# A change to a kernel

A Trainium2 kernel in raw Bass. Each change is traced through the code before it is run; then its result is given, and at the end why.

## The inputs

From the reference program:

~~~python
D_MODEL = 2048
BATCH = 1
SEQ = 256
DEPTH = 1
MEM_LEN = 256
RWKV_HEADS = 16
RWKV_HEAD_DIM = 64
RWKV_WIDTH = RWKV_HEADS * RWKV_HEAD_DIM
ATT_Q_HEADS = 16
ATT_KV_HEADS = 4
ATT_HEAD_DIM = 64
ATT_WIDTH = ATT_Q_HEADS * ATT_HEAD_DIM
ATT_KV_WIDTH = ATT_KV_HEADS * ATT_HEAD_DIM
MIX_WIDTH = RWKV_WIDTH + ATT_WIDTH
WINDOW = 128
BLOCK = 128
DECAY_RANK = 96
ICLR_RANK = 96
VRES_RANK = 64
GATE_RANK = 256
GN_EPS = 64e-5
RWKV_COLS = 3 * RWKV_WIDTH + 2 * DECAY_RANK + 2 * ICLR_RANK + GATE_RANK
IN_COLS = RWKV_COLS + ATT_WIDTH + 2 * ATT_KV_WIDTH
N_BUCKETS = 32
MAX_DISTANCE = 128
XATT_HEADS = 4
XATT_HEAD_DIM = 128
XATT_WIDTH = XATT_HEADS * XATT_HEAD_DIM
N_GROUPS = 4
EXPERTS_PER_GROUP = 8
TOP_K = 2
D_EXPERT = 512
EPS = 1e-6
NEG_INF = -1e30
kernel_name = "hymba_rwkv7_swa_hmoe_encoder"
~~~

The reference program's inputs, by name, type and shape:

~~~text
x: float32 [1, 256, 2048]
mem: float32 [1, 256, 2048]
w_in: float32 [1, 2048, 5248]
shift_prev: float32 [1, 3712]
shift_next: float32 [1, 3712]
decay_w0: float32 [1, 2, 1024]
decay_w2: float32 [1, 2, 96, 1024]
iclr_a0: float32 [1, 2, 1024]
iclr_a2: float32 [1, 2, 96, 1024]
gate_w2: float32 [1, 256, 1024]
vres_v0: float32 [0, 1024]
vres_w1: float32 [0, 1024, 64]
vres_w2: float32 [0, 64, 1024]
k_k: float32 [1, 1024]
k_a: float32 [1, 1024]
r_k: float32 [1, 1024]
ln_x_gain: float32 [1, 1024]
ln_x_bias: float32 [1, 1024]
att_sink: float32 [1, 16]
att_out_gain: float32 [1, 1024]
rel_bias_table: float32 [32, 16]
w_out: float32 [1, 2048, 2048]
norm_mix: float32 [1, 2048]
norm_xatt: float32 [1, 2048]
mem_norm: float32 [1, 2048]
xatt_wq: float32 [1, 2048, 512]
xatt_wk: float32 [1, 2048, 512]
xatt_wv: float32 [1, 2048, 512]
xatt_wo: float32 [1, 512, 2048]
norm_moe: float32 [1, 2048]
router_coarse_w: float32 [1, 2048, 4]
router_coarse_b: float32 [1, 4]
router_fine_w: float32 [1, 2048, 32]
router_fine_b: float32 [1, 4, 8]
expert_w_gate: float32 [1, 4, 8, 2048, 512]
expert_w_up: float32 [1, 4, 8, 2048, 512]
expert_w_down: float32 [1, 4, 8, 512, 2048]
final_norm: float32 [2048]
~~~

## The kernel

This version passes the check below. Parts that the changes do not touch are left out, as marked.

~~~python
import math
from contextlib import ExitStack
import numpy as np
import concourse.bass as bass
from concourse import mybir
F32 = mybir.dt.float32
I32 = mybir.dt.int32
ALU = mybir.AluOpType
ACT = mybir.ActivationFunctionType
AX = mybir.AxisListType
ds = bass.ds
P = 128
D, T, TB = 2048, 256, 2
# ... lines 14 to 17 left out
CH = 64
NCH = T // CH
AH = 16
BAND = 3 * P
XH, XD = 4, 128
NE, NG, EPG, F = 32, 4, 8, 512
# ... lines 24 to 29 left out
ID, BO, MK, SM, SU, ON, IO, TV, LT, HB, TH, IC = 0, 128, 256, 512, 768, 896, 1024, 1088, 1092, 1156, 1157, 1161
# ... lines 31 to 62 left out
class Chain:
    def __init__(self, eng, sem):
        self.eng, self.sem, self.base, self.n = eng, sem, 0, 0
    def add(self, ins):
        ins.then_inc(self.sem, 1)
        self.n += 1
    def sync(self):
        self.eng.wait_ge(self.sem, self.base + self.n)
    def link(self, ins):
        self.add(ins)
        self.sync()
    def enter(self, i, per):
        self.before = self.base + self.n
# ... lines 76 to 83 left out
def encoder(nc, a, out):
    with ExitStack() as ctx:
# ... lines 86 to 89 left out
        ring = sb("ring", [P, 3, SLOT])
# ... lines 91 to 95 left out
        aa = rest[:, 24 * T:40 * T].rearrange("p (z c t) -> p z c t", z=2, t=T)
# ... lines 97 to 105 left out
        ps = ctx.enter_context(nc.psum_tensor("ps", [P, 8, 512], F32))
        ident = cst[:, ID:ID + P]
# ... lines 108 to 143 left out
        GG = early[:, 0:2048].rearrange("p (g e i m t) -> p g e i m t", g=4, e=2, i=2, m=2)
        GB, GK = GG[:, :, :, 0], GG[:, :, :, 1]
        XB = early[:, 2048:3072].rearrange("p (g e n) -> p g e n", g=4, e=2)
        X = early[:, 3072:4096].rearrange("p (g m e n) -> p g m e n", g=4, m=2, e=2)
        PRN = [early[:, o:o + 1536].rearrange("p (g e k n) -> p g e k n", g=4, e=2, k=3) for o in (4096, 5632)]
        TT = early[:, 7168:7424].rearrange("p (g n) -> p g n", g=4)
        AR = late[:, 0:1024].rearrange("p (z m t) -> p z m t", z=2, m=2)
        BT = late[:, 1024:1536].rearrange("p (z t) -> p z t", z=2)
        KT = late[:, 1536:2048].rearrange("p (z t) -> p z t", z=2)
        BKh = late[:, 2048:3072].rearrange("p (m z t) -> p m z t", m=2, z=2)
        NB = late[:, 3072:4608].rearrange("p (g n) -> p g n", g=4)
# ... lines 155 to 223 left out
        ya_tr ya_ev rw_sq rw_n2 rw_bonus_in rw_bon rw_q rw_exp rw_prep rw_n2e rw_y0e rw_gram rw_mask rw_gnow rw_v0 rw_sums rw_pv rw_kv rw_x0
        rw_x0ev rw_pt rw_pte rw_rh rw_tte rw_r1 rw_xf rw_xe rw_y0 rw_s rw_se rw_ys rw_yp
# ... lines 226 to 228 left out
        S = {n: sem(n) for n in names}
# ... lines 230 to 408 left out
        def _(pool):
# ... lines 410 to 435 left out
            for n in range(4 * CT):
                pool.wait_ge(S["rw_mask"], n + 1)
                pool.tensor_tensor(PRN[1][:, n % 4, :, 1, :], GB[:, n % 4, :, 0, :], eye, ALU.add).then_inc(S["rw_r1"], 1)
            pool.wait_ge(S["rw_tte"], 4 * CT)
# ... lines 440 to 453 left out
            pool.memset(xg, 0.0).then_inc(S["zeroed"], 1)
            pool.wait_ge(S["zeroed"], 5)
            pool.wait_ge(S["h_out"], 16 * TB)
            def gather():
                pool.indirect_dma_start(xg, None, h_dram.ap(), bass.IndirectOffsetOnAxis(sidx[:, 0:1], 0),
                                        bounds_check=T - 1, oob_is_err=False).then_inc(S["gathered"], 16)
            pool.wait_ge(S["r_cnt"], 1)
            pool.wait_ge(S["m_tr"], 1)
            gather()
            pool.wait_ge(S["r_cntv"], 1)
            blocks = pool.value_load(nblk[0:1, 0:1], min_val=1, max_val=T // CAP)
            with pool.Fori(0, blocks) as b:
                def following(duo, first=False):
                    pool.wait_ge(S["gathered"], 16 * duo + 16)
                    pool.sem_inc(S["pool_step"], 1)
                    pool.wait_ge(S["r_cnt"], duo + 2)
                    pool.wait_ge(S["m_tr"], 4 * duo + 5)
                    pool.sem_inc(S["pool_step"], 1)
                    if first:
                        pool.wait_ge(S["w_part"], 7 * b + 7)
                        pool.sem_inc(S["pool_step"], 1)
                        pool.memset(xg, 0.0).then_inc(S["zeroed"], 1)
                        pool.wait_ge(S["zeroed"], b + 6)
                        pool.sem_inc(S["pool_step"], 1)
                    gather()
                following(b * (NE // 2), first=True)
                with pool.Fori(1, NE // 2) as d:
                    following(b * (NE // 2) + d)
            pool.wait_ge(S["gathered"], blocks * (8 * NE) + 16)
        def stat(n, k):
            return st[:, n * 6 + 2 * k:n * 6 + 2 * k + 2]
        NORMS = [(tokA, tokB, tokB, hnT, P_MIX), (memtok, tokB, memtok, memT, P_MEM),
                 (tokA, tokB, tokB, hnT, P_XATT)]
        S_BANK = (4, 0)
        WO_BANK, TR_BANK = (0, 1, 2, 3, 4, 5, 0, 1), (0, 1, 2, 3, 4, 5, 2, 3)
        @block.scalar
        def _(act):
            ac = Chain(act, S["act_chain"])
            A = nc.scalar.activation
            act.dma_start(cst[:], a["cst"]).then_inc(S["cst_in"], 16)
            rows(act, 0)
            def log_and_exp():
                nc.scalar.add_instruction(mybir.InstLoadActFuncSet(name=nc.get_next_instruction_name(), act_func_set_id=LOG_EXP_SET))
            log_and_exp()
            eps = dprm[:, 38:39]
            def squares(n, ready, value):
                src, junk = NORMS[n][0], NORMS[n][1]
                act.wait_ge(ready, value)
                for b in range(TB):
                    A(junk[:, b, :], src[:, b, :], ACT.Square, accum_out=stat(n, 0)[:, b:b + 1]).then_inc(S["sq_done"], 1)
            def std(n, turn_, ready, value, width=D):
                act.wait_ge(S[ready], value)
                A(stat(n, 2), stat(n, 0), ACT.Ln, scale=1.0 / width, bias=eps).then_inc(S["ln_done"], 1)
                act.wait_ge(S["ln_done"], 2 + turn_)
                A(stat(n, 2), stat(n, 2), ACT.Exp, scale=-0.5).then_inc(S["std_done"], 1)
            def turned(n):
                dst, g = NORMS[n][3], NORMS[n][4]
                for k in range(2, KD, 4):
                    act.wait_ge(S["hn_tr"], KD // 2 * n + k // 2 + 1)
                    for c in (k, k + 1):
                        src = ps[:, k // 2, T * (c % 2):T * (c % 2) + T]
                        ins = A(dst[:, c, :], src, ACT.Copy, scale=prm[:, g + c:g + c + 1])
                    ins.then_inc(S["hn_ev_a"], 1)
            for b in range(TB):
                act.wait_ge(S[f"x_in{b}"], 16)
                A(tokB[:, b, :], tokA[:, b, :], ACT.Square, accum_out=stat(0, 0)[:, b:b + 1]).then_inc(S["sq_done"], 1)
                act.wait_ge(S["sq_done"], b + 1)
# ... lines 521 to 525 left out
            def tile_raw(m, n, rows_):
# ... lines 527 to 529 left out
                A(raw[0:rows_, n % 2, 1:T + 1], ps[0:rows_, m % 2, 0:T], ACT.Copy).then_inc(S["tile_ev"], 1)
            def lora_out(c):
                act.wait_ge(S["lora_mm"], c + 1)
                for z in range(2):
                    A(sw[:, z, c, :], ps[:, 2 + z, 0:T], ACT.Sigmoid, bias=prm[:, P_W0 + 8 * z + c:P_W0 + 8 * z + c + 1])
                    A(aa[:, z, c, :], ps[:, 4 + z, 0:T], ACT.Sigmoid, bias=prm[:, P_A0 + 8 * z + c:P_A0 + 8 * z + c + 1])
                A(gg[:, c, :], ps[:, 6, 0:T], ACT.Copy).then_inc(S["lora_ev"], 1)
# ... lines 537 to 543 left out
            for m in range(6, 18):
                act.wait_ge(S["tile_mm"], m)
                src = ps[:, (m - 1) % 2, 0:T]
                if m < 8:
                    A(kx[0:64, m - 6, 0, :], src[0:64], ACT.Copy)
                    A(kx[64:128, m - 6, 1, :], src[64:128], ACT.Copy).then_inc(S["tile_ev"], 1)
                elif m < 10:
                    A(vtok[:, m - 8, :], src, ACT.Copy).then_inc(S["tile_ev"], 1)
                else:
                    A(qT[:, m - 10, :], src, ACT.Copy).then_inc(S["tile_ev"], 1)
# ... lines 554 to 557 left out
            def pt_out(i):
# ... lines 559 to 561 left out
                A(probT[:, i % 2].rearrange("p e b q -> p (e b q)"), ps[:, 6 + i % 2, :], ACT.Copy).then_inc(S["pt_ev"], 1)
# ... lines 563 to 570 left out
            gam = exps[:, 0:8]
            def exponential(p, n, now=False):
                if n == 0:
                    act.wait_ge(S["rw_q"], p + 1)
                if n == 3 and not now:
                    act.wait_ge(S["rw_gnow"], p)
                if n == 0 and not now:
                    act.wait_ge(S["rw_prep"], p)
                if n in (3, 7):
                    q = slice(0, 3) if n == 3 else slice(5, 8)
                    A(gam[:, q], exps[:, 16:19] if n == 3 else exps[:, 28:31], ACT.Exp, scale=-C0).then_inc(S["rw_exp"], 1)
# ... lines 582 to 591 left out
                A(VAR, VAR, ACT.Ln).then_inc(S["rw_std"], 1)
                act.wait_ge(S["rw_std"], 2 * p + 1)
                A(VAR, VAR, ACT.Exp, scale=-0.5).then_inc(S["rw_std"], 1)
            for j in range(24):
                tile_raw(17 + j, 5 + j, P)
                if 1 <= j <= 16:
                    pt_out(j - 1)
                if j < 16:
                    exp_scores(j)
                if j == 17:
                    act.wait_ge(S["sc_sum"], 17)
                    A(skt, skt, ACT.Exp).then_inc(S["ya_sq"], 1)
                if j == 18:
                    act.wait_ge(S["ya_done"], 18)
                    for b in range(TB):
                        A(yajunk[:, b, :], ya[:, b, :], ACT.Square, accum_out=stat(4, 0)[:, b:b + 1]).then_inc(S["ya_sq"], 1)
                if j == 20:
                    for n in range(8):
                        exponential(0, n, now=True)
                    std(4, 1, "ya_sq", 3, C)
                if j == 21:
                    key_norm(0)
            for c in range(CT):
                act.wait_ge(S["ya_tr"], c // 2 * 2 + 2)
                A(yaT[:, c, :], ps[:, 2 + c // 2, T * (c % 2):T * (c % 2) + T], ACT.Copy,
                  scale=prm[:, P_AG + c:P_AG + c + 1]).then_inc(S["ya_ev"], 1)
            def pair_(p, first, last, next_):
                if first:
                    act.wait_ge(S["zeroed"], 4)
                    for n in range(8):
                        exponential(1, n)
# ... lines 623 to 631 stand in the diff
                        continue
                    act.wait_ge(S["rw_pt"], 24 * p + n + 1)
                    k = (slice(0, 3, 2), slice(0, 3), slice(0, 3), slice(0, 3), slice(1, 3), slice(1, 2))[l]
                    got = ps[:, 2 * g:2 * g + 2, 0:3 * CH].rearrange("p e (k n) -> p e k n", k=3)
# ... lines 636 to 641 stand in the diff
                      ACT.Copy).then_inc(S["rw_xe"], 1)
                for i in range(3):
                    for z in range(2):
                        act.wait_ge(S["rw_s"], 6 * p + 2 * i + z + 1)
                        A(SS[:, z, i % 2, :], ps[:, S_BANK[i % 2] + 2 * z, T:T + CH], ACT.Copy).then_inc(S["rw_se"], 1)
                if next_:
                    for n in range(8):
                        exponential(p + 2, n)
            pair_(0, True, False, True)
            with act.Fori(0, CT - 3) as i:
                pair_(i + 1, False, False, True)
            pair_(CT - 2, False, False, False)
            pair_(CT - 1, False, True, False)
            head_std(CT - 1)
            squares(1, S["mem_in"], 16)
            std(1, 2, "sq_done", 4)
            turned(1)
            squares(2, S["op_add"], 8)
            std(2, 3, "sq_done", 6)
            for f in range(4):
                act.wait_ge(S["xk_mm"], f + 1)
                A(kxT[:, f, :], ps[:, f, 0:T], ACT.Copy).then_inc(S["xk_ev"], 1)
            for b in range(TB):
                act.wait_ge(S["xk_mm"], 5 + b)
                A(vx[:, b, :], ps[:, 4 + b, :], ACT.Copy).then_inc(S["xk_ev"], 1)
            turned(2)
            def queries(f):
                act.wait_ge(S["xk_mm"], 7 + f)
                A(qxT[:, f, :], ps[:, f % 2, 0:T], ACT.Copy).then_inc(S["xk_ev"], 1)
            def exp_head(h):
                act.wait_ge(S["xs_max"], h + 1)
# ... lines 673 to 676 left out
            def head_turned(h):
                act.wait_ge(S["xs_tr"], h + 1)
                A(xpT[:, h].rearrange("p b t -> p (b t)"), ps[:, 4 + h % 2, :], ACT.Copy).then_inc(S["xs_trev"], 1)
            def head_out(h):
                act.wait_ge(S["xo_mm"], h + 1)
                A(oT[:, h, :], ps[:, 6 + h % 2, 0:T], ACT.Copy).then_inc(S["xo_ev"], 1)
# ... lines 683 to 699 left out
            def rows_turned(n, c0=0):
# ... lines 701 to 703 left out
                A(hnT[:, k:k + 4 - c0, P * b:P * b + P], src, ACT.Copy).then_inc(S["r_ev"], 1)
# ... lines 705 to 717 left out
            ac.link(A(rt[:, 100:108].rearrange("p (b n) -> p b n", b=2), rt[:, 100:108].rearrange("p (b n) -> p b n", b=2), ACT.Exp))
# ... lines 719 to 721 left out
            with act.Fori(0, blocks) as b:
# ... lines 723 to 725 left out
                def table(d):
                    duo = b * (NE // 2) + d
                    act.wait_ge(S["r_tab"], duo + 1)
                    for e in range(2):
                        for h in range(2):
                            ins = A(tab[CAP * h:CAP * h + CAP, ds(2 * d + e, 1)].rearrange("p o v -> p (o v)"),
                                    ps[CAP * e:CAP * e + CAP, 6, 3 * e:3 * e + 3], ACT.Copy)
                    ins.then_inc(S["r_tabok"], 1)
                def turned_rows(j, duo):
                    act.wait_ge(S["r_oht"], duo + 1)
                    act.wait_ge(S["comb"], 4 * j + 4)
                    for e in range(2):
                        for h in range(2):
                            ins = A(OHT[CAP * h:CAP * h + CAP, e], ps[CAP * e:CAP * e + CAP, 7, 0:T], ACT.Copy)
                    ins.then_inc(S["r_ohtok"], 1)
                def job(d, i, first=False, last=False):
# ... lines 742 to 747 left out
                    if i and not last:
# ... lines 749 to 755 left out
                    A(ysb[:, 0:F], ps[:, 4, :], ACT.Copy).then_inc(S["m_ya"], 1)
                    if last:
# ... lines 758 to 763 left out
                        A(ysb[:, F:2 * F], ps[:, 5, :], ACT.Copy).then_inc(S["m_yv"], 1)
# ... lines 765 to 772 left out
                job(NE // 2 - 1, 1, last=True)
# ... lines 774 to 786 left out
            def scaled(t, h):
                A(fin_part(t, h, 0), gained[:, t, F * h:F * h + F], ACT.Copy, scale=stat(5, 2)[:, t:t + 1]).then_inc(S["fin_a"], 1)
# ... lines 789 to 796 left out
        def _(dve):
# ... lines 798 to 831 left out
            dc.link(V.tensor_tensor(dprm[:, 0:30], prm[:, P_SP:P_SP + 30], prm[:, P_SN:P_SN + 30], ALU.add))
            dc.link(V.tensor_scalar(dprm[:, 0:30], dprm[:, 0:30], -1.0, 1.0, ALU.mult, ALU.add))
            dc.link(V.tensor_scalar(dprm[:, 30:38], prm[:, P_KA:P_KA + 8], -1.0, 1.0, ALU.mult, ALU.add))
            def shift(m, n, dst, col, rows_, scratch):
                dve.wait_ge(S["tile_ev"], m + 1)
                r, o = raw[0:rows_, n % 2], scratch[0:rows_, n % 2]
                dc.link(V.tensor_scalar(o, r[:, 1:T + 1], dprm[0:rows_, col:col + 1], None, ALU.mult))
                dc.link(V.scalar_tensor_tensor(o, r[:, 0:T], prm[0:rows_, P_SP + col:P_SP + col + 1], o, ALU.mult, ALU.add))
# ... lines 840 to 851 left out
            def biased(i):
# ... lines 853 to 861 left out
                last = BAND - 1 - (P if qb == 0 else 0)
                keys = slice(last, last - T if last >= T else None, -1)
# ... lines 864 to 866 left out
                dc.link(V.tensor_reduce(negm[:, qb, hs], pr, AX.X, ALU.max))
                dc.link(V.tensor_tensor(negm[:, qb, hs], negm[:, qb, hs], sinkb[:, hs], ALU.max))
# ... lines 869 to 883 left out
            dc.link(V.tensor_tensor(den, den, skt, ALU.add))
            dc.link(V.reciprocal(den, den))
# ... lines 886 to 889 left out
            gam, gam_now = exps[:, 0:8], exps[:, 8:16]
# ... lines 891 to 893 left out
            def tile_of(arr, p):
                return arr[:, ds(p, 1), :].rearrange("p o t -> p (o t)")
# ... lines 896 to 898 left out
            def keys(p):
                dc.link(V.tensor_scalar(ew[:, KKR], tile_of(rkv, p + 8), of(P_KK, p), None, ALU.mult))
                V.tensor_tensor(ew[:, SQ], ew[:, KKR], ew[:, KKR], ALU.mult).then_inc(S["rw_sq"], 1)
            def sums(p, z):
                dc.add(V.tensor_tensor_scan(ew[:, CS0 + z], cst[:, SM:SM + T], tile_of(sw[:, z], p), 0.0, ALU.mult, ALU.add))
# ... lines 904 to 911 left out
                    q = ew[:, (Q0, CS1)[z]].rearrange("p (c t) -> p c t", c=NCH)
                    dc.add(V.tensor_tensor(q, ew[:, CS0 + z].rearrange("p (c t) -> p c t", c=NCH), thb, ALU.subtract))
                dc.add(V.tensor_tensor(exps[:, 16:19], th[:, 0:3], th[:, 1:4], ALU.add))
                dc.add(V.tensor_tensor(exps[:, 28:31], th[:, 4:7], th[:, 5:8], ALU.add))
            def before(p):
                dc.sync()
                dc.add(V.tensor_tensor(ew[:, QA], ew[:, Q0], tile_of(sw[:, 0], p), ALU.subtract))
                V.tensor_tensor(ew[:, Q1], tile_of(sw[:, 1], p), ew[:, CS1], ALU.subtract).then_inc(S["rw_q"], 1)
            def scaled_keys(p, part):
                dc.sync()
                for z in range(2):
                    if part == 0:
                        dc.add(V.tensor_scalar(ew[:, KD0 + z], tile_of(aa[:, z], p), of(P_KA, p), dprm[:, ds(p + 30, 1)], ALU.mult, ALU.add))
                    else:
                        dc.add(V.tensor_tensor(ew[:, KD0 + z], ew[:, KD0 + z], tile_of(rkv, p + 8), ALU.mult))
            def bonus_terms(p):
                dc.sync()
                dc.link(V.tensor_tensor(ew[:, BON], ew[:, KD0], ew[:, KD1], ALU.add))
                V.scalar_tensor_tensor(ew[:, BON], ew[:, BON], of(P_RK, p), tile_of(rkv, p), ALU.mult, ALU.mult).then_inc(S["rw_bonus_in"], 1)
            def square_sums(src):
                V.tensor_scalar(ew[:, SQ], src, 1e-24, None, ALU.max).then_inc(S["rw_n2e"], 1)
            def bonus(p, src):
                dc.add(V.tensor_tensor(ew[:, BON], src, tile_of(rkv, p + 16), ALU.mult))
            def key_norms(p):
                dve.wait_ge(S["rw_nrm"], 2 * p + 2)
            def unit_keys():
                dc.sync()
                dc.add(V.tensor_tensor(ew[:, KKR], ew[:, KKR], ew[:, SQ], ALU.mult))
            def products_ar(p, z):
                dve.wait_ge(S["rw_exp"], 2 * p + z + 1)
                dc.sync()
                er, ea = (E_R0, E_A0) if z == 0 else (E_R1, E_A1)
                dc.add(V.scalar_tensor_tensor(AR[:, z, 0, :], ew[:, KKR], -1.0, ew[:, ea], ALU.mult, ALU.mult))
                dc.add(V.tensor_tensor(AR[:, z, 1, :], tile_of(rkv, p), ew[:, er], ALU.mult))
            def products_bk(p, z):
                eb = E_B0 if z == 0 else E_B1
                dc.add(V.tensor_tensor(BT[:, z, :], ew[:, KKR], ew[:, eb], ALU.mult))
                dc.link(V.tensor_tensor(KT[:, z, :], ew[:, KD0 + z], ew[:, eb], ALU.mult))
                dc.link(V.tensor_tensor(BT[:, z, :], BT[:, z, :], tile_of(aa[:, z], p), ALU.mult))
            def products_out(z, signal=True):
                gb = gam[:, 4 * z:4 * z + 4].unsqueeze(2).broadcast_to([P, NCH, CH])
                for m, src in ((0, BT), (1, KT)):
                    ins = V.tensor_tensor(BKh[:, m, z, :].rearrange("p (c t) -> p c t", c=NCH),
                                          src[:, z, :].rearrange("p (c t) -> p c t", c=NCH), gb, ALU.mult)
                    if z == 1 and m == 1 and signal:
                        ins.then_inc(S["rw_prep"], 1)
                    else:
                        dc.add(ins)
            def deviation(p, src):
                dve.wait_ge(S["rw_yp"], p + 1)
                dc.link(V.scalar_tensor_tensor(DEV, src, -1.0 / 64, Yp, ALU.mult, ALU.add))
                V.tensor_tensor(DSQ, DEV, DEV, ALU.mult).then_inc(S["rw_dsq"], 1)
            def variance(src):
                V.tensor_scalar(VAR, src, 1.0 / 64, GN_EPS, ALU.mult, ALU.add).then_inc(S["rw_vare"], 1)
            def inverse_std(p):
                dve.wait_ge(S["rw_std"], 2 * p + 2)
            def normed_head(p):
                dc.sync()
                dc.link(V.tensor_tensor(DEV, DEV, VAR, ALU.mult))
                dc.add(V.tensor_scalar(DEV, DEV, of(P_LG, p), of(P_LB, p), ALU.mult, ALU.add))
            def gated(p):
                dc.sync()
                dc.link(V.tensor_tensor(DEV, DEV, BNS, ALU.add))
                V.tensor_tensor(tile_of(gg, p), DEV, tile_of(gg, p), ALU.mult).then_inc(S["rw_out"], 1)
            def quotients(p):
                dve.wait_ge(S["rw_exp"], 2 * p)
                for z in range(2):
                    sums(p, z)
                middles()
                about()
                before(p)
            def mask(p, g):
                z = g // 2
                mk = cst[:, MK + P * z:MK + P * z + P].unsqueeze(1).unsqueeze(1).broadcast_to([P, 2, 2, P])
                dve.wait_ge(S["rw_gram"], 4 * p + g + 1)
                V.tensor_tensor(GG[:, g].rearrange("p e i m t -> p e i (m t)"),
                                ps[:, 2 * g:2 * g + 2, 0:T].rearrange("p e (i n) -> p e i n", i=2), mk, ALU.mult).then_inc(S["rw_mask"], 1)
            def pair_(p, first, last, next_):
                for g in range(3):
                    mask(p, g)
                dve.wait_ge(S["rw_sums"], p + 1)
                if not first:
                    deviation(p - 1, ps[:, 6, T:2 * T])
                if not last:
                    square_sums(ps[:, 7, T:2 * T])
                mask(p, 3)
                dc.add(V.tensor_copy(RH.rearrange("p (z b) t -> p z (b t)", z=2), AR[:, :, 1, :]))
                if not last:
                    for part in range(2):
                        scaled_keys(p + 1, part)
                if next_:
                    quotients(p + 2)
                dve.wait_ge(S["rw_pt"], 24 * p + 8)
                if not first:
                    variance(ps[:, 7, T:2 * T])
                V.tensor_copy(PRN[0][:, 3].rearrange("p e k n -> p e (k n)"), ps[:, 6:8, 0:3 * CH]).then_inc(S["rw_pv"], 1)
                if not last:
                    key_norms(p + 1)
                    unit_keys()
                    products_ar(p + 1, 0)
                    products_bk(p + 1, 0)
                    products_out(0)
                if not first:
                    inverse_std(p - 1)
                    normed_head(p - 1)
                    gated(p - 1)
                dc.add(V.tensor_copy(BNS, ew[:, BON]))
                if not last:
                    bonus_terms(p + 1)
                    products_ar(p + 1, 1)
                    products_bk(p + 1, 1)
                    products_out(1)
                dve.wait_ge(S["rw_gnow"], p + 1)
                for g in range(4):
                    z, b = g // 2, g % 2
                    dve.wait_ge(S["rw_rh"], 4 * p + g + 1)
                    if g == 3 and not last:
                        bonus(p + 1, ps[:, 5, T:2 * T])
                    rh = RH[:, g, :].rearrange("p (c t) -> p c t", c=2)
                    dc.add(V.tensor_tensor(rh, rh, ps[:, 2 * g:2 * g + 2, P:P + CH], ALU.add))
                    c = 1 - b
                    V.scalar_tensor_tensor(TT[:, g, :], cst[:, IC:IC + CH], gam_now[:, 4 * z + 1 + b:4 * z + 2 + b],
                                           ps[:, 2 * g + c, 0:CH], ALU.mult, ALU.add).then_inc(S["rw_tte"], 1)
                if not last:
                    dve.wait_ge(S["rw_tte"], 4 * p + 4)
                    V.tensor_copy(gam_now, gam).then_inc(S["rw_gnow"], 1)
                dve.wait_ge(S["rw_y0"], 2 * p + 2)
                V.tensor_copy(Yp.rearrange("p (c t) -> p c t", c=NCH), ps[:, 0:4, T:T + CH]).then_inc(S["rw_y0e"], 1)
                if next_:
                    keys(p + 2)
                dc.sync()
                dve.wait_ge(S["rw_y0e"], p + 1)
                dve.wait_ge(S["rw_ys"], 6 * p + 6)
                dc.link(V.tensor_tensor(Yp[:, CH:T], Yp[:, CH:T], ps[:, 5, T + CH:2 * T], ALU.add))
                V.tensor_tensor(Yp[:, 0:T - CH], Yp[:, 0:T - CH], ps[:, 7, T:2 * T - CH], ALU.add).then_inc(S["rw_yp"], 1)
            projected(19)
            keys(0)
            for z in range(2):
                sums(0, z)
            middles()
            about()
            before(0)
            projected(20)
            dve.wait_ge(S["std_done"], 1)
            for b in range(TB):
                V.tensor_scalar(ya[:, b, :], ya[:, b, :], stat(4, 2)[:, b:b + 1], None, ALU.mult).then_inc(S["ya_hn"], 1)
            projected(21)
            dve.wait_ge(S["rw_n2"], 1)
            square_sums(ps[:, 7, 0:T])
            for part in range(2):
                scaled_keys(0, part)
            bonus_terms(0)
            projected(22)
            key_norms(0)
            unit_keys()
            for z in range(2):
                products_ar(0, z)
                products_bk(0, z)
            dc.sync()
            V.tensor_copy(gam_now, gam).then_inc(S["rw_gnow"], 1)
            dve.wait_ge(S["rw_gnow"], 1)
            for z in range(2):
                products_out(z, signal=False)
            dve.wait_ge(S["rw_bon"], 1)
            bonus(0, ps[:, 7, 0:T])
            dc.sync()
            dve.sem_inc(S["rw_prep"], 1)
            projected(23)
            for n in range(4):
                dve.wait_ge(S["v_tr"], n + 1)
                V.tensor_copy(Vtok[:, n % 2, F * (n // 2):F * (n // 2) + F], ps[:, 6 + n % 2, :]).then_inc(S["v_ev"], 1)
            keys(1)
            quotients(1)
            pair_(0, True, False, True)
            PER = 41
            with dve.Fori(0, CT - 3) as i:
                dc.enter(i, PER)
                pair_(i + 1, False, False, True)
                dc.leave(PER, CT - 3)
            pair_(CT - 2, False, False, False)
            pair_(CT - 1, False, True, False)
            dve.wait_ge(S["rw_mu"], 1)
            deviation(CT - 1, ps[:, 7, 0:T])
            dve.wait_ge(S["rw_var"], 1)
            variance(ps[:, 7, T:2 * T])
            inverse_std(CT - 1)
            normed_head(CT - 1)
            gated(CT - 1)
            normed(1)
            dve.wait_ge(S["x2_in"], 16)
            for n in range(8):
                b, q = n % 2, slice(F * (n // 2), F * (n // 2) + F)
                dve.wait_ge(S["op_mm"], n + 1)
                V.tensor_tensor(tokA[:, b, q], tokA[:, b, q], ps[:, n, :], ALU.add).then_inc(S["op_add"], 1)
            turned(1)
            normed(2)
            turned(2)
            for h in range(XH):
                dve.wait_ge(S["xs_mm"], h + 1)
                m_ = exps[:, 8 + 2 * h:10 + 2 * h]
                dc.link(V.tensor_reduce(m_, ps[:, 2 + h % 2, :].rearrange("p (b m) -> p b m", b=2), AX.X, ALU.max))
# ... lines 1113 to 1115 left out
                dc.link(V.reciprocal(dn, dn))
# ... lines 1117 to 1147 left out
            def ranks(x, n, pairs, out_):
# ... lines 1149 to 1156 left out
                dc.link(V.tensor_reduce(out_, pairs, AX.X, ALU.add))
# ... lines 1158 to 1162 left out
            dc.link(V.tensor_scalar(goh, rank[:, :, 0:NG], 0.0, None, ALU.is_equal))
# ... lines 1164 to 1167 left out
            dc.link(V.tensor_reduce(fs, t32.rearrange("p b (g x) -> p b x g", g=NG), AX.X, ALU.add))
# ... lines 1169 to 1171 left out
            dc.link(V.tensor_scalar(both, rank, 2.0, None, ALU.is_lt))
# ... lines 1173 to 1191 left out
            dc.link(V.tensor_reduce(f2, two, AX.X, ALU.add))
# ... lines 1193 to 1198 left out
            dc.link(V.tensor_tensor(pos, ps[:, 1, 0:2 * NE].rearrange("p (b n) -> p b n", b=2), free, ALU.add))
# ... lines 1200 to 1206 left out
            dc.link(V.tensor_reduce(cnt[:, 4:5], ps[:, 3, 0:NE], AX.X, ALU.max))
            dc.link(V.tensor_tensor(cnt[:, 0:4], cnt[:, 4:5].broadcast_to([P, 4]), cst[:, TH:TH + 4], ALU.is_gt))
            dc.link(V.tensor_reduce(cnt[:, 5:6], cnt[:, 0:4], AX.X, ALU.add))
# ... lines 1210 to 1220 left out
            dc.link(V.tensor_tensor(w1, w1, pg, ALU.mult))
            dc.link(V.reciprocal(w1, w1))
            dc.link(V.tensor_tensor(w1, w1, stat(3, 2).unsqueeze(2), ALU.mult))
            dc.link(V.tensor_tensor(w2, w1, ex, ALU.mult))
# ... lines 1225 to 1250 left out
            with dve.Fori(0, blocks) as b:
# ... lines 1252 to 1257 left out
                def job(d, i, first=False, last=False):
                    duo = b * (NE // 2) + d
                    j = b * NE + 2 * d + i
                    if i and not last:
                        picked(duo + 1)
                    if last:
# ... lines 1264 to 1271 left out
                    if not first and not last:
# ... lines 1273 to 1278 left out
                    if not first and not last:
                        add_rows(j - 1, 2, COMB_BANK)
                        add_rows(j - 1, 3, COMB_BANK)
                    if last:
                        dc.link(V.tensor_scalar(pos, pos, -float(CAP), None, ALU.add))
# ... lines 1284 to 1292 left out
                    if last:
# ... lines 1294 to 1300 left out
                    if i and not last:
# ... lines 1302 to 1309 left out
                job(NE // 2 - 1, 1, last=True)
# ... lines 1311 to 1327 left out
        def _(pe):
            mm = nc.tensor.matmul
            tr = nc.tensor.transpose
# ... lines 1331 to 1336 left out
            def turn(n):
                src = NORMS[n][2]
                for k in range(KD):
                    for b in range(TB):
                        o = T * (k % 2) + P * b
                        ins = tr(ps[:, k // 2, o:o + P], src[:, b, P * k:P * k + P], ident)
# ... lines 1343 to 1346 left out
            def first_turn(b, k):
                o = T * (k % 2) + P * b
                return tr(ps[:, k // 2, o:o + P], tokB[:, b, P * k:P * k + P], ident)
# ... lines 1350 to 1355 left out
            for i in range(2):
                tr(ps[:, 7, P * i:P * i + P], praw[:, i, :], ident)
            for j in range(3):
                ins = tr(ps[:, 7, 208 + 2 * j:210 + 2 * j], plow[:, j:j + 4 * DR - 2:3], ident[0:2, 0:2])
# ... lines 1360 to 1439 left out
            def turn_p(i):
# ... lines 1441 to 1443 left out
                for e in range(2):
                    for b in range(TB):
                        o = P * (2 * e + b)
                        ins = tr(ps[:, 6 + i % 2, o:o + P], prob[:, i % 2, e, P * b:P * b + P], ident)
# ... lines 1448 to 1482 left out
            for c in range(CT):
                for b in range(TB):
                    o = T * (c % 2) + P * b
                    ins = tr(ps[:, 2 + c // 2, o:o + P], ya[:, b, P * c:P * c + P], ident)
                ins.then_inc(S["ya_tr"], 1)
            def v_turn(n):
                b = n % 2
                if n < 2:
                    pe.wait_ge(S["rw_prep"], 1)
# ... lines 1492 to 1494 left out
                for c in range(4):
                    ins = tr(ps[:, 6 + b, P * c:P * c + P], rkv[:, 16 + 4 * (n // 2) + c, P * b:P * b + P], ident)
# ... lines 1497 to 1501 left out
            def pair_(p, first, last):
                pe.wait_ge(S["rw_prep"], p + 1)
                for g in range(4):
# ... lines 1505 to 1511 left out
                    if g == 0 and not first:
                        pe.wait_ge(S["rw_y0e"], p)
                    if g == 2 and not first:
                        pe.wait_ge(S["rw_yp"], p)
                    for i, keys_ in enumerate((BT, KT)):
                        for c in range(2):
                            t = slice(P * b + CH * c, P * b + CH * c + CH)
                            for e in range(2):
                                q = half_of(e)
                                ins = mm(ps[half_of(c), 2 * g + e, P * i:P * i + P], keys_[q, z, t], AR[q, z, :, t], start=True, stop=True)
                    ins.then_inc(S["rw_gram"], 1)
                if not first:
                    ins = mm(ps[:, 6, T:2 * T], ones2, Yp, start=True, stop=True)
                if not last:
                    pe.wait_ge(S["rw_sq"], p + 2)
                    ins = mm(ps[:, 7, T:2 * T], ones2, ew[:, SQ], start=True, stop=True)
                ins.then_inc(S["rw_sums"], 1)
                def value(q, b, e):
                    return Vtok[q, b, P * p + CH * e:P * p + CH * e + CH]
                def tiles():
                    return [(e, r, half_of(r), half_of(r ^ e)) for e in range(2) for r in range(2)]
                def turned_keys(g):
                    z, b = g // 2, g % 2
                    pe.wait_ge(S["rw_v0"], 4 * p + g + 1)
                    for e, r, q, o in tiles():
                        f, t = half_of(e), P * b + CH * r
                        ins = mm(ps[o, 2 * g + e, CH:P], AR[f, z, 0, t:t + CH], ident[f, f], start=True, stop=True)
                    ins.then_inc(S["rw_x0"], 1)
                for g in range(4):
                    z, b = g // 2, g % 2
                    pe.wait_ge(S["rw_mask"], 4 * p + g + 1)
# ... lines 1543 to 1560 stand in the diff
                        for e, r, q, _ in tiles():
                            nt = NB[q, g, CH * e:CH * e + CH]
                            ins = mm(ps[q, 2 * g + e, 0:CH], nt, GB[q, g, e, 0, :], start=True, stop=True)
                        ins.then_inc(S["rw_pt"], 1)
                        continue
                    if n == 11:
                        pe.wait_ge(S["rw_pv"], p + 1)
                    else:
                        pe.wait_ge(S["rw_pte"], 23 * p + (n - 3 if n < 11 else n - 4))
                    if l < 5:
                        for e, r, q, o in tiles():
                            mm(ps[o, 2 * g + e, P:P + CH], src[q, g, e, 0, :], src[q, g, e, 2, :], start=True, stop=True)
                    if l == 1:
                        pe.wait_ge(S["rw_r1"], 4 * p + g + 1)
                    lo = 0 if l < 4 else 1
                    for e, r, q, o in tiles():
                        mm(ps[o, 2 * g + e, CH * lo:P], src[q, g, e, 2, :], src[q, g, e, lo:2, :].rearrange("p k n -> p (k n)"),
                           start=True, stop=False)
                    for e, r, q, o in tiles():
                        ins = mm(ps[o, 2 * g + e, CH:P], ident[q, q], src[q, g, e, 1, :], start=False, stop=True)
                    if n == 7 and not first:
# ... lines 1582 to 1587 stand in the diff
                        ins = mm(ps[o, 2 * g + e, 0:P], PRN[0][q, g, e, 1, :], XB[q, g, e, :], start=True, stop=True)
# ... lines 1589 to 1594 stand in the diff
                        for e in range(2):
                            mm(ps[half_of(e), 2 * g + h, P:P + CH], X[q, g, 1, e, :], GB[q, g, e, 1, :], start=True, stop=True)
                    q = half_of(c)
                    for e in range(2):
                        ins = mm(ps[half_of(e), 2 * g + c, 0:CH], X[q, g, 1, e, :], NB[q, g, P + CH * e:P + CH * e + CH],
                                 start=True, stop=True)
                    if g == 2 and not last:
                        pe.wait_ge(S["rw_bonus_in"], p + 2)
                        ins = mm(ps[:, 5, T:2 * T], ones2, ew[:, BON], start=True, stop=True)
                    ins.then_inc(S["rw_rh"], 1)
                for b in range(TB):
                    pe.wait_ge(S["rw_tte"], 4 * p + b + 1)
                    for z in range(2):
                        g = 2 * z + b
                        for h in range(2):
                            q = half_of(h)
                            for e in range(2):
                                mm(ps[half_of(e), 2 * b + h, T:T + CH], X[q, g, 0, e, :], GB[q, g, e, 1, :], start=z == 0, stop=False)
                        for h in range(2):
                            q = half_of(h)
                            for e in range(2):
                                ins = mm(ps[half_of(e), 2 * b + h, T:T + CH], value(q, b, e), GK[q, g, e, 1, :], start=False, stop=z == 1)
                    ins.then_inc(S["rw_y0"], 1)
                pe.wait_ge(S["rw_tte"], 4 * p + 4)
                def chunk(i, z):
                    c = i if z == 0 else 3 - i
                    return c, 2 * z + c // 2, c % 2
                def inputs(i):
                    for z in range(2):
                        c, g, h = chunk(i, z)
                        q = half_of(h)
                        for e in range(2):
                            mm(ps[half_of(e), S_BANK[i % 2] + 2 * z, T:T + CH], NB[q, g, P + CH * e:P + CH * e + CH], X[q, g, 0, e, :],
                               start=True, stop=False)
                        for e in range(2):
                            ins = mm(ps[half_of(e), S_BANK[i % 2] + 2 * z, T:T + CH], NB[q, g, T + CH * e:T + CH * e + CH], value(q, g % 2, e),
# ... lines 1631 to 1716 left out
            def head_turn(h):
# ... lines 1718 to 1720 left out
                for m in range(TB):
                    for b in range(TB):
                        o = T * m + P * b
                        ins = tr(ps[:, 4 + h % 2, o:o + P], xp[:, h, b, P * m:P * m + P], ident)
# ... lines 1725 to 1757 left out
            def row_turn(n):
# ... lines 1759 to 1764 left out
                for i in range(4):
                    o = F * (n // 2) + P * i
                    bank = TR_BANK[n] + (n == 7 and i >= 2)
                    ins = tr(ps[:, bank, P * i:P * i + P], tokA[:, b, o:o + P], ident)
# ... lines 1769 to 1813 left out
            def stay_warm(n):
                for _ in range(WARM_ROUTE[n]):
                    mm(ps[:, 5, 0:T], ident, cst[:, ID:ID + T], start=True, stop=True)
            for _ in range(SMALL):
                mm(ps[0:32, 5, 0:1], ident[:, 0:32], ident[:, 0:1], start=True, stop=True)
# ... lines 1819 to 1828 left out
            def turn(duo, i):
# ... lines 1830 to 1832 left out
                for k in range(4 * i, 4 * i + 4):
                    ins = tr(ps[:, 2 + i % 2, P * (k % 4):P * (k % 4) + P], xg[:, P * k:P * k + P], ident)
# ... lines 1835 to 1874 left out
            with pe.Fori(0, blocks) as b:
                def job(quad, r, first=False, last=False):
# ... lines 1877 to 1917 left out
                    if last:
# ... lines 1919 to 1930 left out
                    for q in range(4):
                        if last and q == 2:
# ... lines 1933 to 1942 left out
                    if i == 0:
                        pe.wait_ge(S["r_cnt"], duo + 1)
                        for t in range(TB):
                            ins = tr(ps[:, 7, P * t:P * t + P], OH[:, t].rearrange("p e c -> p (e c)"), ident)
                        ins.then_inc(S["r_oht"], 1)
                    if not first and not last:
# ... lines 1949 to 1952 left out
                    pe.wait_ge(S["r_tabok"], duo + 1 if first or i == 0 or last else duo + 2)
                    pe.wait_ge(S["m_hg"], j + 2)
                    pe.wait_ge(S["m_hT"], j + 1)
                    for c in range(2):
                        ins = tr(ps[:, 6, P * c:P * c + P], hg[:, c:T:2], ident)
                    ins.then_inc(S["m_htr"], 1)
                    if not first and not last:
# ... lines 1960 to 1966 left out
                    for n in range(2):
                        if n == 1 and not first and not last:
# ... lines 1969 to 1973 left out
                        for k in range(4):
                            if last and (n, k) == (1, 2):
# ... lines 1976 to 1984 left out
                    if last:
# ... lines 1986 to 2003 left out
                for r in range(4):
                    job(NE // 4 - 1, r, last=r == 3)
# ... lines 2006 to 2026 left out
~~~

## The check

Each version is built for the chip and then run in the instruction-level simulator with its race detector on. The run must end, and the outputs must be finite and agree with the reference within bounds. A version can fail by a data race, a semaphore race, a deadlock, NaN or inf, wrong values, a read of memory that it has not written, or a refusal by the build. The simulator fills memory that was never written with NaN and refuses most reads of bytes that still belong to an earlier tile. The race detector takes semaphore waits and drains, with what follows from them, as order. Queue order serves between TensorE's matmuls and transposes, except in the row-tile case below; on another engine it does not order a compute instruction's write after an earlier compute instruction's read, whatever the distance. It also counts as data races, when nothing orders them, two engines on one PSUM bank and 32-partition quadrant, reads included; two matmuls from different row tiles of one tiling mode into one bank and quadrant; and two Pool instructions in which different Q7 cores both read or both write the same 16 partitions, the cores being counted from each operand's start partition. A wait on an engine's compute instruction covers its earlier compute instructions. Most reads of SBUF or PSUM bytes last written under another tensor's name are refused, padding included.

## Change 1, to the kernel above

~~~diff
--- before.py
+++ after.py
@@ -623,9 +623,14 @@
                 if not last:
                     key_norm(p + 1)
                 for g in range(4):
-                    act.wait_ge(S["rw_x0"], 4 * p + g + 1)
+                    act.wait_ge(S["rw_x0"], 6 * p + g + 1)
                     A(XB[:, g], ps[:, 2 * g:2 * g + 2, 0:P], ACT.Copy)
-                    A(NB[:, g], ps[:, 2 * g, P:F], ACT.Copy).then_inc(S["rw_x0ev"], 1)
+                    A(NB[:, g, 0:P], ps[:, 2 * g, P:T], ACT.Copy).then_inc(S["rw_x0ev"], 1)
+                def keys_turned(g0):
+                    act.wait_ge(S["rw_x0"], 6 * p + 5 + g0 // 2)
+                    for g in (g0, g0 + 1):
+                        ins = A(NB[:, g, P:F - P], ps[:, 2 * g, T:F], ACT.Copy)
+                    ins.then_inc(S["rw_x0ev"], 1)
                 for n in range(24):
                     l, g = n // 4, n % 4
                     if n == 7:
@@ -636,6 +641,8 @@
                     A(PRN[(l + 1) % 2][:, g, :, k], got[:, :, k], ACT.Copy).then_inc(S["rw_pte"], 1)
                     if n == 9 and not first:
                         head_std(p - 1)
+                    if n in (19, 23):
+                        keys_turned(0 if n == 19 else 2)
                 for g in range(4):
                     act.wait_ge(S["rw_xf"], 4 * p + g + 1)
                     A(X[:, g].rearrange("p m e n -> p e m n"), ps[:, 2 * g:2 * g + 2, 0:P].rearrange("p e (m n) -> p e m n", m=2),
@@ -1543,18 +1550,23 @@
                     for e, r, q, _ in tiles():
                         mm(ps[q, 2 * g, P + CH * e:P + CH * e + CH], GB[q, g, e, 0, :], ident[q, q], start=True, stop=True)
                     for e, r, q, o in tiles():
-                        mm(ps[o, 2 * g + e, 0:CH], GK[q, g, e, 0, :], value(q, b, e), start=True, stop=True)
-                    for m in range(2):
-                        ins = tr(ps[:, 2 * g, T + P * m:T + P * m + P], BKh[:, m, z, P * b:P * b + P], ident)
+                        ins = mm(ps[o, 2 * g + e, 0:CH], GK[q, g, e, 0, :], value(q, b, e), start=True, stop=True)
                     ins.then_inc(S["rw_v0"], 1)
                     if g >= 1:
                         turned_keys(g - 1)
                 turned_keys(3)
+                def turned_ahead(g0):
+                    for g in (g0, g0 + 1):
+                        z, b = g // 2, g % 2
+                        pe.wait_ge(S["rw_pte"], 23 * p + (16 if g0 == 0 else 20) + g)
+                        for m in range(2):
+                            ins = tr(ps[:, 2 * g, T + P * m:T + P * m + P], BKh[:, m, z, P * b:P * b + P], ident)
+                    ins.then_inc(S["rw_x0"], 1)
                 for n in range(24):
                     l, g = n // 4, n % 4
                     src = PRN[l % 2]
                     if l == 0:
-                        pe.wait_ge(S["rw_x0ev"], 4 * p + g + 1)
+                        pe.wait_ge(S["rw_x0ev"], 6 * p + g + 1)
                         for e, r, q, _ in tiles():
                             nt = NB[q, g, CH * e:CH * e + CH]
                             mm(ps[q, 2 * g + e, P:P + CH], GB[q, g, e, 0, :], nt, start=True, stop=True)
@@ -1582,6 +1594,8 @@
                         pe.wait_ge(S["rw_dsq"], p)
                         ins = mm(ps[:, 7, T:2 * T], ones2, DSQ, start=True, stop=True)
                     ins.then_inc(S["rw_pt"], 1)
+                    if n in (19, 23):
+                        turned_ahead(0 if n == 19 else 2)
                 for g in range(4):
                     pe.wait_ge(S["rw_pte"], 23 * p + 19 + g + 1)
                     for e, r, q, o in tiles():
@@ -1589,6 +1603,8 @@
                     ins.then_inc(S["rw_xf"], 1)
                 for g in range(4):
                     c = 1 - g % 2
+                    if g == 0:
+                        pe.wait_ge(S["rw_x0ev"], 6 * p + 6)
                     pe.wait_ge(S["rw_xe"], 4 * p + g + 1)
                     for h in range(2):
                         q = half_of(h)
~~~

### Trace

1. The diff, in order.
 - ACT hunk 1: the wait on `rw_x0` moves from 4 to 6 per pair. The `NB` copy narrows to columns 0:128 from `ps[:, 2g, 128:256]`. A new `keys_turned(g0)` copies `ps[:, 2g, 256:512]` to `NB[:, g, 128:384]` for two g, with one `rw_x0ev` increment.
 - ACT hunk 2: `keys_turned` is called after n = 19 and n = 23.
 - PE hunk 1: the two transposes of `BKh` leave the g loop. `rw_v0` now rides on the last `GK` matmul. A new `turned_ahead(g0)` waits on `rw_pte`, does the transposes and increments `rw_x0`. The l = 0 wait on `rw_x0ev` goes to 6 per pair.
 - PE hunk 2: `turned_ahead` is called after n = 19 and n = 23.
 - PE hunk 3: at g = 0 of the rh loop, a wait for `rw_x0ev` >= 6p+6.

2. Semaphore counts. `turned_keys` gives 4 `rw_x0` per pair and `turned_ahead` 2, so 6. Pair 0: g waits 1..4, then `6*p + 5 + g0 // 2` is 5 for g0 = 0 and 6 for g0 = 2. Pair 3: 19..22, 23, 24. Pair 7: 43..46, 47, 48. On `rw_x0ev`: 4 from the g loop and 2 from `keys_turned`; PE waits 6p+g+1, then 6p+6. The counts agree. Each semaphore has one incrementing engine, in queue order. Whether unseen lines wait on `rw_x0` or `rw_x0ev` is not printed in full; the printed vector lines use neither.

3. The `rw_pte` wait in `turned_ahead`. There are 23 increments per pair, because n = 11 is given to the vector engine (`rw_pv`). For n < 11 the count after n is n+1; for n > 11 it is n. For l = 4, n = 16+g, the count is 16+g; for l = 5, n = 20+g, it is 20+g. So `16 + g` for g0 = 0 names n = 16, 17, and `20 + g` for g0 = 2 names n = 22, 23. ACT has then read `ps[:, 2g:2g+2, 0:192]` of that group at that layer.

4. Does PE write a bank that another engine uses? `turned_ahead(0)` writes banks 0 and 2, columns 256:512, after PE's n = 19. PE's n = 20, 21 (l = 5, g = 0, 1) come after it in the queue, so the last ACT reads of banks 0 and 2 are n = 16, 17, which the waits cover. `turned_ahead(2)` writes banks 4 and 6 after n = 22, 23 are evacuated. Among the vector engine's uses of these banks: `mask` reads columns 0:256 earlier, and PE waits for its `rw_mask`. `deviation` reads `ps[:, 6, T:2*T]` and `variance` reads bank 7.

5. Bank 6, columns 256:512, holds the mean of Yp from `mm(ps[:, 6, T:2 * T], ones2, Yp...)`. `deviation(p-1)` reads it before `mask(p, 3)`, and PE passes `rw_mask` 4p+4 long before n = 23. The wait on mask 4 covers the earlier vector read.

6. The ACT side of the same banks. `keys_turned(0)` follows ACT's n = 19 in its queue and reads banks 0 and 2. PE after `turned_ahead(0)` goes on to n = 20, which writes bank 0, columns `CH * lo:P` = 64:128, and n = 21 writes bank 2. Is PE's n = 20 held until ACT has read bank 0? PE's wait at n = 20 is `rw_pte` >= 23p + (n-4) = 23p+16, which is n = 16's evacuation. That is already met in `turned_ahead(0)`, by its first wait. Its other wait is none: l = 5 has no `rw_x0ev`.

7. Could the order come otherwise? ACT reads `ps[:, 0, 256:512]` after `rw_x0` >= 6p+5, which the last transpose of `turned_ahead(0)` raises. PE's next instructions are the matmuls of n = 20 into bank 0 (`ps[o, 2 * g + e, CH:P]` with g = 0, e = 0) and then into bank 2 at n = 21. Nothing on PE waits for `rw_x0ev` 6p+5 before `if g == 0: pe.wait_ge(S["rw_x0ev"], 6 * p + 6)` in the rh loop. ACT's own read of bank 0 can therefore run while PE writes bank 0 columns 64:128, both on all quadrants. The Trainium skill's PSUM page states that two engines on one bank and quadrant collide, whichever columns they touch.

8. Is there an indirect hold? ACT also owes n = 18, 19 before `keys_turned(0)`, needing `rw_pt` 24p+19 and 24p+20, which PE raises before `turned_ahead`. PE's n = 20 needs only ACT's n = 16; n = 21 needs 17; n = 22 needs 18; n = 23 needs 19. All of those precede `keys_turned(0)` on ACT. So PE may pass through n = 20..23 with the ACT read outstanding, and no wait orders them. For bank 2 (g = 1) the same holds against n = 21.

9. The second call. After `turned_ahead(2)`, PE goes to the `rw_xf` loop: g = 0 writes banks 0 and 1, waiting on `rw_pte` 23p+20, which is ACT's n = 20. That follows `keys_turned(0)` on ACT. For g = 2, PE waits on 23p+22 and writes bank 4 `0:P`, while `keys_turned(2)` on ACT after n = 23 reads bank 4 columns 256:512. PE's waits up to 23p+23 are met by ACT's n = 23, before `keys_turned(2)`. So banks 4 and 6 meet the same conflict.

10. The rest, briefly. `NB[:, g, 128:384]` is read by PE only in the rh loop and `inputs`, after `rw_x0ev` 6p+6; NB's old readers in pair p-1 precede PE's later `rw_x0` increments. `BKh` is a longer-lived operand: the vector engine's `products_out(0)` for pair p+1 writes `BKh[:, m, 0, ...]` after `rw_pv` and `key_norms(p + 1)`, in the middle of layer 2.

11. That write against `turned_ahead(0)`, which reads `BKh[:, m, z=0, ...]` of pair p after n = 19. In the old order, the transposes preceded `rw_v0`, hence the `rw_pt` 24p+8 that the vector engine waits on before `products_out(0)`. Now the reads come at n = 19. The vector's waits ahead of it are `rw_pt` 24p+8, `rw_nrm` and `rw_exp`, and ACT's increments of `rw_exp` for p+1 come in the preceding pair's tail. None of the printed ones covers n = 19. `products_out(1)` likewise writes z = 1 before `rw_gnow`, `rw_rh` are awaited. So the transposes read `BKh` unordered with its overwrite; with the likely timing, pair 0's keys would be replaced by pair 1's, which would also be wrong values. The detector meets the missing order first.

12. Deadlock question: ACT `keys_turned(0)` needs `turned_ahead(0)`, which needs ACT's n = 17; `turned_ahead(2)` needs n = 23, which ACT does after `keys_turned(0)`. No cycle appears. No new operand form: fp32 transposes and the copies keep their shapes.

13. Forecast: two independent unordered pairs appear, the `BKh` overwrite against the late transposes and the PSUM bank reads against PE's next matmuls. Neither has a wait on the printed lines, so a data race is expected; wrong values would only rank behind it.

Verdict before the run: it fails with a data race (chance of passing: 4 in 100).

### Result

The version failed with a data race.

~~~text
RaceCondition: Single-core race (core 0)
READ(ring) without proper synchronization with prior op WRITE(ring) which is DVE instruction #271, but this READ is only synchronized with DVE instructions through #264.
Prior Instruction I-2561 : DVE TensorTensor wait:S[dve_chain]>=157 out=[dt.float32@ring_set+18432:[[24576, 128], [1, 256]]] in=[dt.float32@ring_set+17408:[[24576, 128], [1, 256]], dt.float32@exps_set:[[32, 128], [1, 4], [0, 64]]] op=AluOpType.mult  update:S[dve_chain]++1
Current Instruction I-5195 :  PE Matmult wait:S[rw_pte]>=16 out=[dt.float32@ps_set+256:[[4096, 128], [1, 128]]] in=[dt.float32@cst_sb_set:[[1225, 128], [1, 128]], dt.float32@ring_set+18432:[[24576, 128], [1, 128]]] start_tensor_calc=True stop_tensor_calc=True is_transpose=True tile_size=(128, 128) tile_position=(0, 0) 
~~~

## Trying a fix

Step 11 found this fault: DVE I-2561, #271, is the `BKh` product at `ring_set+18432`, and PE transpose I-5195 at `rw_pte`>=16 is covered only through #264. `products_out` must wait for both late transposes. Steps 6 to 9's bank conflict needs `rw_x0ev` waits too.

~~~diff
--- before.py
+++ after.py
@@ -1018,4 +1018,5 @@
                     products_ar(p + 1, 0)
                     products_bk(p + 1, 0)
+                    dve.wait_ge(S["rw_x0"], 6 * p + 5)
                     products_out(0)
                 if not first:
@@ -1028,4 +1029,5 @@
                     products_ar(p + 1, 1)
                     products_bk(p + 1, 1)
+                    dve.wait_ge(S["rw_x0"], 6 * p + 6)
                     products_out(1)
                 dve.wait_ge(S["rw_gnow"], p + 1)
@@ -1597,6 +1599,10 @@
                     if n in (19, 23):
                         turned_ahead(0 if n == 19 else 2)
+                    if n == 19:
+                        pe.wait_ge(S["rw_x0ev"], 6 * p + 5)
                 for g in range(4):
                     pe.wait_ge(S["rw_pte"], 23 * p + 19 + g + 1)
+                    if g == 2:
+                        pe.wait_ge(S["rw_x0ev"], 6 * p + 6)
                     for e, r, q, o in tiles():
                         ins = mm(ps[o, 2 * g + e, 0:P], PRN[0][q, g, e, 1, :], XB[q, g, e, :], start=True, stop=True)
~~~

Direction 0 of `BKh` is now overwritten after the fifth `rw_x0` of the pair, direction 1 after the sixth, and the tensor engine returns to banks 0, 2, 4 and 6 only after the copies. No cycle is seen: `rw_pv`, all ACT layers and the Pool sums need nothing behind the new vector waits. Waits leave `PER` at 41. A left-out waiter with old counts is the main remaining risk. Chance of passing: 85 in 100.

The patched version passed the check.

The run confirms the waits together, not on a chip; no hunk was tested alone. The patch cures both faults: each `BKh` half is overwritten after its transposes, and PE returns to the four banks after the `NB` copies. It keeps the late transposes but gives up overlap: DVE's later work in the pair waits behind `rw_x0`, and PE's n = 20 behind both copies. The `rw_x0ev` wait at `if g == 0:` is now redundant.

## Why change 1 failed

The rule that decides the case is in the Trainium skill's overview: engines synchronize only through semaphores, so a buffer may be overwritten on one engine only behind a wait that covers the other engine's read. Before the change the transposes stood ahead of `rw_v0`, so DVE's `rw_pt` 24p+8 wait covered them. A chip could be harmed: pair 0 could transpose pair 1's keys (not run).

The trace in hindsight. Step 11 decided it, naming this pair.

Step 3 is false: "n = 11 is given to the vector engine". It is n = 7 (DVE copies group 3 after `rw_pt` 24p+8); PE's n = 11 merely waits for it. Counts are n+1 below 7 and n above, so n = 9 gives 9, not 10; the values from 16 on stand. Its columns `0:192` are false too: by `k`, ACT reads 64:192 at layer 4 and 64:128 at layer 5. The "mean" in step 5 is a sum, which `deviation` scales by `-1.0 / 64`.

Step 11 says `rw_exp` for p+1 comes "in the preceding pair's tail"; for p = 0 it is the head of `pair_(0)`, `exponential(1, n)`. Step 12 says that the copies keep their shapes, but the `NB` copy of 384 columns became one of 128 and one of 256.

The second fault of steps 7 to 9 was not reported by a run. The patched version lacks it: PE waits for `rw_x0ev` 6p+5 before n = 20 and 6p+6 before it writes bank 4 in the `rw_xf` loop.

To carry over. When a read of a buffer moves later on one engine, find the next overwrite of that buffer on the other engine and check that a wait ahead of that overwrite still covers the moved read.
